# A change to a kernel

A Trainium2 kernel in raw Bass. Each change is traced through the code before it is run; then its result is given, and at the end why.

## The inputs

From the reference program:

~~~python
D_MODEL = 1024
BATCH = 1
SEQ = 512
DEPTH = 1
CHUNK = 64
D_MIX = D_MODEL
HEAD_DIM = 64
ATT_WIDTH = 3 * D_MIX // 8
ATT_HEADS = ATT_WIDTH // HEAD_DIM
ATT_PAST_CHUNKS = 8
ATT_BAND = (ATT_PAST_CHUNKS + 1) * CHUNK
REL_CLIP = 128
ML_WIDTH = 3 * D_MIX // 8
ML_HEADS = ML_WIDTH // HEAD_DIM
CONV_WIDTH = 4
GLA_WIDTH = D_MIX - ATT_WIDTH - ML_WIDTH
GLA_HEADS = 4
GLA_DV = GLA_WIDTH // GLA_HEADS
GLA_DK = GLA_DV // 2
GLA_KW = GLA_HEADS * GLA_DK
GLA_RANK = 16
GLA_TAU = 16.0
IN_SPLITS = (ATT_WIDTH, ATT_WIDTH, ATT_WIDTH, ATT_WIDTH,
             ML_WIDTH, ML_WIDTH, ML_WIDTH, ML_WIDTH, ML_HEADS, ML_HEADS, ML_WIDTH,
             GLA_KW, GLA_KW, GLA_WIDTH, GLA_RANK, GLA_WIDTH)
D_IN = sum(IN_SPLITS)
EPS = 1e-6
NEG = -1e30
MLA_HEADS = 8
QK_NOPE_DIM = 64
QK_ROPE_DIM = 32
QK_HEAD_DIM = QK_NOPE_DIM + QK_ROPE_DIM
V_HEAD_DIM = 64
Q_LORA_RANK = 256
KV_LORA_RANK = 128
ROPE_THETA = 10000.0
Q_BLOCK = 128
MLA_OUT = MLA_HEADS * V_HEAD_DIM
RWKV_HEADS = 8
def setup_inputs(seed=0):
    out = dict(first_inputs(seed))
    for name, value in second_inputs(seed + 1).items():
        if name != "x":
            out[name + "_2"] = value
    return out
def setup_inputs(seed=0):
    import zlib
    import numpy as np
    out = dict(_drawn_inputs(seed))
    spreads = {}
    factors = {'b_alpha': 2.772,
     'rel_bias': 7.004,
     'q_norm_g_2': 3.966,
     'kv_norm_g_2': 3.301,
     'mla_out_g_2': 4.472,
     'rwkv_w2_2': 8.0,
     'rwkv_a0_2': 4.002,
     'rwkv_a2_2': 4.034,
     'rwkv_k_k_2': 8.0,
     'rwkv_k_a_2': 5.991,
     'rwkv_gn_g_2': 6.605,
     'rwkv_gn_b_2': 7.302,
     'router_b_2': 3.964,
     'exp_b1_2': 8.0,
     'exp_b2_2': 6.427,
     'ln2_g_2': 2.809,
     'ln2_b_2': 2.863}
    for name, (base, spread) in spreads.items():
        noise = np.random.default_rng([zlib.crc32(name.encode()), seed]).standard_normal(out[name].shape)
        drawn = base * np.exp(spread * noise) if base else spread * noise
        out[name] = __import__('jax').numpy.asarray(drawn.astype(out[name].dtype))
    for name, factor in factors.items():
        out[name] = (out[name] * factor).astype(out[name].dtype)
    return out
~~~

## The kernel

This version passes the check below. Parts that the changes do not touch are left out, as marked.

~~~python
import math
from contextlib import ExitStack
import concourse.bass as bass
import concourse.mybir as mybir
import numpy as np
ALU = mybir.AluOpType
ACT = mybir.ActivationFunctionType
AX = mybir.AxisListType
F32 = mybir.dt.float32
BF16 = mybir.dt.bfloat16
F32R = mybir.dt.float32r
I32 = mybir.dt.int32
U32 = mybir.dt.uint32
P = 128
SEQ = 512
D = 1024
TT = SEQ // P
# ... lines 18 to 35 left out
QL, KVL, ROPE, NOPE, VD = 256, 128, 32, 64, 64
QK = NOPE + ROPE
NH = 8
MLA_IN = QL + KVL + ROPE
RW = 512
RH = 8
RP = RH // 2
# ... lines 43 to 47 left out
E = 32
TOPK = 4
# ... lines 50 to 58 left out
RSLOT = 2048
# ... lines 60 to 63 left out
        self.sem = nc.alloc_semaphore(name=name)
# ... lines 65 to 72 left out
        self.sem = nc.alloc_semaphore(name=name)
# ... lines 74 to 78 left out
class Core:
    def __init__(self, nc, ctx):
        self.nc = nc
        self.ctx = ctx
        self.banks = ctx.enter_context(nc.psum_tensor("banks", [P, NBANK, 512], F32))
        self.far = ExitStack()
        self.x = ctx.enter_context(nc.sbuf_tensor("x_tokens", [P, TT, D], F32))
        self.ident = ctx.enter_context(nc.sbuf_tensor("ident", [P, P], F32))
# ... lines 87 to 113 left out
class Carve:
    def __init__(self, flat):
        self.flat = flat
        self.at = 0
    def __call__(self, *shape):
        n = 1
        for d in shape:
            n *= d
        piece = self.flat[:, self.at:self.at + n]
        self.at += n
        assert self.at <= self.flat.shape[1], self.at
        if len(shape) == 1:
            return piece
        names = " ".join("abcde"[i] for i in range(len(shape)))
        sizes = {"abcde"[i]: d for i, d in enumerate(shape[1:], 1)}
        return piece.rearrange(f"p ({names}) -> p {names}", **sizes)
# ... lines 130 to 133 left out
def projection(c, name, loads, units, beside=None, split=None, under_way=0):
# ... lines 135 to 151 left out
    with nc.Block(name) as block:
        @block.sync
        def _(sp):
            for g, (dst, src, free_after) in enumerate(loads):
# ... lines 156 to 162 left out
                sp.dma_start(dst, src).then_inc(landed[g % RING].sem, 16)
# ... lines 164 to 188 left out
        def make_parts(engine, who, g):
            if who == "act":
# ... lines 191 to 193 left out
                nc.scalar.activation(split["part"](0, g), split["raw"](g), ACT.Copy).then_inc(c.high_parts.sem, 1)
# ... lines 195 to 223 left out
def turned(c, name, src, dst, tiles, evac):
    nc = c.nc
    with nc.Block(name) as block:
        @block.tensor
        def _(pe):
            for f in range(tiles):
                if f >= NBANK:
                    copied_by = c.act_done if f % 2 else c.dve_done
                    pe.wait_ge(copied_by.sem, copied_by.at((f - NBANK) // 2 + 1))
                for t in range(TT):
                    last = nc.tensor.transpose(c.banks[:, f % NBANK, t * P:(t + 1) * P], src(t, f), c.ident[:])
                last.then_inc(c.products.sem, 1)
        @block.scalar
        def _(act):
            for f in range(1, tiles, 2):
                act.wait_ge(c.products.sem, c.products.at(f + 1))
                evac("act", f, dst(f), c.banks[:, f % NBANK, :]).then_inc(c.act_done.sem, 1)
        @block.vector
        def _(dve):
            for f in range(0, tiles, 2):
                dve.wait_ge(c.products.sem, c.products.at(f + 1))
                evac("dve", f, dst(f), c.banks[:, f % NBANK, :]).then_inc(c.dve_done.sem, 1)
    c.products.passed(tiles)
    c.act_done.passed(tiles // 2)
    c.dve_done.passed((tiles + 1) // 2)
def turned_parts(c, name, src, parts, tiles, gain=None, loads=()):
    nc = c.nc
    assert tiles <= NBANK
    with nc.Block(name) as block:
        @block.sync
        def _(sp):
            for g, (dst, src_dram, _) in enumerate(loads):
                sp.dma_start(dst, src_dram).then_inc(c.landed[g].sem, 16)
# ... lines 257 to 279 left out
def mixers(c, A, mod, b1_parts, unused_rows, y, vec, rows_in):
# ... lines 281 to 283 left out
    def own(name, step=1):
        signals.append(Signal(nc, "mix_" + name, step))
        return signals[-1]
# ... lines 287 to 303 left out
    RAWS, PLACES, ROW = 2, 3, 32
    gates_at, cols_at = first[2], first[3] + 2
    tile_at = [cols_at + 6 + 2 * t for t in range(TT)]
    units = [(h, j) for h in range(H) for j in range(TT)]
# ... lines 308 to 359 left out
    with ExitStack() as ctx:
        def sb(name, shape, dt=F32):
            return ctx.enter_context(nc.sbuf_tensor(name, shape, dt))
# ... lines 363 to 396 left out
        diff, into, outof, carry = (sb(name, [P, TT]) for name in ("gla_diff", "gla_into", "gla_outof", "gla_carry"))
# ... lines 398 to 412 left out
        with nc.Block("mixers") as block:
# ... lines 414 to 696 left out
            def _(act):
# ... lines 698 to 700 left out
                def high(n):
# ... lines 702 to 709 left out
                    nc.scalar.activation(parts[:, n % PLACES, 0, :, 0:width[g]], raw[:, n % RAWS, :, 0:width[g]],
                                         ACT.Copy).then_inc(hi_ready.sem, 1)
                def copied(dst, src, scale=1.0):
                    return nc.scalar.activation(dst, src, ACT.Copy, scale=scale)
# ... lines 714 to 758 left out
                def exps():
# ... lines 760 to 765 left out
                    nc.scalar.activation(outof[:], diff[:], ACT.Exp, scale=1.0 / TAU).then_inc(exps_done.sem, 1)
                def gla_take(t):
                    act.wait_ge(go_ready.sem, t + 1)
                    copied(y_gla[:, t, :], c.banks[:, 7, 0:GW]).then_inc(go_taken.sem, 1)
# ... lines 770 to 773 left out
                def ml_take(h):
# ... lines 775 to 777 left out
                    copied(den[:, :, h], o[:, :, HD]).then_inc(mo_taken.sem, 1)
# ... lines 779 to 784 left out
                def att_copy(i):
# ... lines 786 to 789 left out
                    copied(pT[:, i % 2, 0:(t + 1) * P], c.banks[:, 6, 0:(t + 1) * P]).then_inc(at_copied.sem, 1)
# ... lines 791 to 794 left out
                for t in range(TT):
# ... lines 796 to 798 left out
                    nc.scalar.activation(y[:, t, :], c.x[:, t, :], ACT.Copy, scale=stat[:, 1, t:t + 1]).then_inc(normed.sem, 1)
                high(0)
                act.wait_ge(g_in.sem, 16)
                for f in range(DT):
                    act.wait_ge(turned_in.sem, f + 1)
                    nc.scalar.activation(hn[:, 0, f, :], c.banks[:, f, :], ACT.Copy, scale=g_col[:, f:f + 1]).then_inc(hn_hi.sem, 1)
# ... lines 805 to 807 left out
                for m in range(stop_at):
# ... lines 809 to 814 left out
                    if m == gates_at + 1:
                        act.wait_ge(g_turned.sem, 1)
                        copied(rank, c.banks[0:RANK, 4, :]).then_inc(rank_ready.sem, 1)
# ... lines 818 to 1103 left out
def copied(c):
    nc = c.nc
    def evac(who, f, dst, src):
        if who == "act":
            return nc.scalar.activation(dst, src, ACT.Copy)
        return nc.vector.tensor_copy(dst, src)
    return evac
def spread(v, n):
    return v.unsqueeze(1).broadcast_to([P, n, v.shape[-1]])
def joined(c, name, weights, h, vec, before, after, done_with):
# ... lines 1114 to 1116 left out
    def own(signal, step=1):
        signals.append(Signal(nc, name + "_" + signal, step))
        return signals[-1]
    rows_in = before["rows_in"] if entering else own("rows_in", 16)
    RAWS, OUT = 3, 8
    pieces = OUT + (4 if entering else 0)
    landed = [own(f"weights_{i}_in", 16) for i in range(RAWS)]
    x_in, kept, router_in = [own(f"x_{t}_in", 16) for t in range(TT)], own("tiles_kept"), own("router_in", 16)
# ... lines 1125 to 1137 left out
    with ExitStack() as ctx:
        def sb(what, shape, dt=F32):
            return ctx.enter_context(nc.sbuf_tensor(name + "_" + what, shape, dt))
# ... lines 1141 to 1147 left out
        with nc.Block(name) as block:
            @block.gpsimd
            def _(pool):
                nc.clear_and_free_semaphores(done_with)
                if not entering:
                    for i, row_of in enumerate(before["rows"]):
                        pool.dma_start(vec[:, i, :], over_partitions(row_of, D)).then_inc(rows_in.sem, 16)
                    for dst, src in before["final"]:
                        pool.dma_start(dst, src).then_inc(c.final_loaded.sem, 16)
# ... lines 1157 to 1160 left out
            def _(sp):
                def load(n):
# ... lines 1163 to 1165 left out
                    if n < OUT:
                        dst, src = raw[:, n % RAWS, :, :], w_src[:, 2 * kp:2 * kp + 2, half(q)]
                    else:
                        dst, src = raw[:, n % RAWS, :, 0:MLA_IN], after["weights"][:, 2 * kp:2 * kp + 2, 0:MLA_IN]
                    sp.dma_start(dst, src).then_inc(landed[n % RAWS].sem, 16)
# ... lines 1171 to 1174 left out
                if not entering:
                    for dst, src in after["loads"]:
                        sp.dma_start(dst, src).then_inc(router_in.sem, 16)
                    for t in range(TT):
                        sp.wait_ge(made.sem, 2 * t + 2)
                        sp.dma_start(after["rows"][:, t, :], h[:, t, :]).then_inc(c.rows_stored.sem, 16)
                        if t >= 1:
                            sp.wait_ge(kept.sem, t)
                            sp.dma_start(after["sums"][:, t - 1, :], c.x[:, t - 1, :]).then_inc(c.sums_stored.sem, 16)
                    sp.wait_ge(kept.sem, TT)
# ... lines 1185 to 1257 left out
            def _(act):
                def high_y(f):
                    act.wait_ge(y_turned.sem, f + 1)
                    nc.scalar.activation(yT[:, 0, f, :], c.banks[:, f, :], ACT.Copy).then_inc(y_hi.sem, 1)
                def high_w(n):
# ... lines 1263 to 1266 left out
                    nc.scalar.activation(parts[:, n % OUT, 0, :, 0:w], raw[:, n % RAWS, :, 0:w], ACT.Copy).then_inc(w_hi.sem, 1)
# ... lines 1268 to 1273 left out
                def high_h(t):
                    for b in range(2):
                        act.wait_ge(h_turned.sem, 2 * t + b + 1)
                        if entering:
                            dst = after["hT"][:, 0, 4 * b:4 * b + 4, tile(t)]
                        else:
                            dst = after["hT"][:, 4 * b:4 * b + 4, tile(t)]
                        nc.scalar.activation(dst, fours(c.banks[:, 4 + b, :]), ACT.Copy).then_inc((h_hi if entering else h_lo).sem, 1)
# ... lines 1282 to 1284 left out
                def take_latents(t):
                    act.wait_ge(last_ready.sem, t + 1)
                    nc.scalar.activation(after["lat"][:, t, :], c.banks[:, 6 + t % 2, 0:MLA_IN], ACT.Copy).then_inc(last_taken.sem, 1)
# ... lines 1288 to 1311 left out
            def _(dve):
# ... lines 1313 to 1377 left out
                def keep_x(t):
# ... lines 1379 to 1382 left out
                    scaled(c.x, wide, t, slice(0, D), shift).then_inc(kept.sem, 1)
# ... lines 1384 to 1405 left out
def hybrid_then_moe(nc, A, out):
    with ExitStack() as ctx:
# ... lines 1408 to 1416 left out
        with ExitStack() as entry:
# ... lines 1418 to 1420 left out
            hT = c.far.enter_context(nc.sbuf_tensor("hT_parts", [P, 2, DT, SEQ], F32R, side="right"))
# ... lines 1422 to 1427 left out
        raw = raw_free.enter_context(nc.sbuf_tensor("rwkv_raw", [P, RWKV_IN // P * SEQ], F32))
        small = rwkv_small(nc, raw_free)
        with ExitStack() as heads:
            qT = heads.enter_context(nc.sbuf_tensor("mla_qT", [QK, NH, SEQ], F32))
            kT = heads.enter_context(nc.sbuf_tensor("mla_kT", [QK, NH, SEQ], F32))
            v_tok = heads.enter_context(nc.sbuf_tensor("mla_v", [P, TT, NH * VD], F32))
# ... lines 1434 to 1437 left out
            kept = rwkv_kept(c.far.enter_context(nc.sbuf_tensor("rwkv_kept", [P, 3 * RSLOT + 3 * RSLOT], F32, side="right"))[:])
# ... lines 1439 to 1451 left out
def second_projection(c, A, hT, lat, raw, qT, kT, v_tok, flat, later, done_with):
    nc = c.nc
    signals = []
    def own(signal, step=1):
        signals.append(Signal(nc, "second_" + signal, step))
        return signals[-1]
# ... lines 1458 to 1463 left out
    RAWS, PLACES = 2, 3
# ... lines 1465 to 1492 left out
    with ExitStack() as ctx:
        def sb(what, shape, dt=F32):
            return ctx.enter_context(nc.sbuf_tensor("second_" + what, shape, dt))
# ... lines 1496 to 1510 left out
        with nc.Block("second_projection") as block:
# ... lines 1512 to 1530 left out
            def _(pool):
# ... lines 1532 to 1539 left out
                for place, source in later:
                    pool.dma_start(place, source, **slow).then_inc(c.loaded.sem, 16)
# ... lines 1542 to 1606 left out
            def _(act):
                def high(n):
# ... lines 1609 to 1617 left out
                    nc.scalar.activation(parts[:, n % PLACES, 0, :, 0:width], landing[:, n % RAWS, :, 0:width],
                                         ACT.Copy).then_inc(hi_ready.sem, 1)
# ... lines 1620 to 1633 left out
                def take(u):
# ... lines 1635 to 1648 left out
                    else:
                        dst = kT if what == "key" else qT
# ... lines 1651 to 1677 left out
            def _(dve):
# ... lines 1679 to 1723 left out
                def take(u):
# ... lines 1725 to 1730 left out
                    elif what == "value":
                        v.tensor_copy(v_tok[:, i, :], bank).then_inc(by_dve.sem, 1)
# ... lines 1733 to 1743 left out
                    else:
                        dst = kT if what == "key" else qT
# ... lines 1746 to 1792 left out
def rwkv_small(nc, ctx):
    def sb(name, shape):
        return ctx.enter_context(nc.sbuf_tensor(name, shape, F32))
    return dict(into=sb("rwkv_into", [P, RP, TT]), outof=sb("rwkv_outof", [P, RP, TT]), bonus=sb("rwkv_bonus", [P, TT, RH]),
                bd=sb("pair_blocks", [P, P]), g2=sb("rwkv_g2", [P, RW]), cols=sb("rwkv_cols", [P, 6, RP]),
# ... lines 1798 to 1813 left out
    return dict(ar=w(RP, TT, 2, P), bT=w(RP, SEQ), kT=w(RP, SEQ), inverse=w(TT, RH, P))
def attend_and_prepare(c, raw, qT, kT, v_tok, mix, small, kept, done_with):
    nc = c.nc
    signals = []
    def own(name, step=1):
        signals.append(Signal(nc, "prepare_" + name, step))
        return signals[-1]
# ... lines 1821 to 1824 left out
    ar, bT, kT_w = kept["ar"], kept["bT"], kept["kT"]
    into, outof, bonus, bd, wa2, stat = (small[name][:] for name in ("into", "outof", "bonus", "bd", "wa2", "stat"))
# ... lines 1827 to 1836 left out
    units = [(h, t) for t in order for h in range(NH)]
# ... lines 1838 to 1851 left out
    with ExitStack() as ctx:
        def sb(name, shape, **at):
            return ctx.enter_context(nc.sbuf_tensor(name, shape, F32, **at))
# ... lines 1855 to 1858 left out
        mask, ones_of, norm = sb("causal_bias", [P, SEQ]), sb("pair_select", [P, 2]), sb("kk_norms", [P, TT, RH])
        with nc.Block("attend_and_prepare") as block:
            @block.gpsimd
            def _(pool):
# ... lines 1863 to 1892 left out
                for f in range(RP):
                    pool.wait_ge(normed.sem, f + 1)
                    g.tensor_tensor(bT[:, f, :], kk[:, f, :], a[:, f, :], ALU.mult).then_inc(ka_ready.sem, 1)
# ... lines 1896 to 1902 left out
            def _(pe):
# ... lines 1904 to 1917 left out
                def out(i):
# ... lines 1919 to 1923 left out
                    for b in range(t + 1):
                        last = nc.tensor.matmul(c.banks[:, 4 + g % 2, h * VD:(h + 1) * VD], pT[:, i % 2, tile(b)],
                                                v_tok[:, b, h * VD:(h + 1) * VD], start=(b == 0), stop=(b == t))
# ... lines 1927 to 1942 left out
                def turn_inverses():
                    pe.wait_ge(inv_ready.sem, 1)
                    for t in range(TT):
                        last = nc.tensor.transpose(c.banks[0:RH, 7, tile(t)], norm[:, t, :], c.ident[:])
# ... lines 1947 to 1982 left out
            def _(act):
                def copy(i):
# ... lines 1985 to 1988 left out
                    nc.scalar.activation(pT[:, i % 2, 0:w], c.banks[:, 2 + i % 2, 0:w], ACT.Copy).then_inc(copied_p.sem, 1)
# ... lines 1990 to 1994 left out
                def growing(f):
# ... lines 1996 to 1999 left out
                    nc.scalar.activation(ar[:, f, :, 1, :], by_tile(F[:, f, :]), ACT.Exp, scale=DECAY).then_inc(ar_in.sem, 1)
# ... lines 2001 to 2012 left out
                for i in range(n + 2):
# ... lines 2014 to 2021 left out
                    if i == 14:
                        nc.scalar.activation(into, into, ACT.Exp, scale=DECAY)
                        nc.scalar.activation(outof, outof, ACT.Exp, scale=DECAY)
# ... lines 2025 to 2027 left out
            def _(dve):
                v = nc.vector
                def hide(i):
# ... lines 2031 to 2036 left out
                    v.tensor_tensor_reduce(out=s[:, i % 3, 0:w], in0=c.banks[:, i % 2, 0:w], in1=mask[:, SEQ - w:SEQ], scale=-1.0,
# ... lines 2038 to 2052 left out
                def cumulate(f):
# ... lines 2054 to 2058 left out
                    v.tensor_copy(into[:, f, :], F_t[:, :, MID])
                    v.tensor_tensor(outof[:, f, :], F_t[:, :, P - 1], F_t[:, :, MID], ALU.subtract).then_inc(scanned.sem, 1)
# ... lines 2061 to 2076 left out
                def minus_kk(f):
# ... lines 2078 to 2080 left out
                    v.scalar_tensor_tensor(out=ar[:, f, :, 0, :], in0=by_tile(kk[:, f, :]), scalar=-1.0, in1=by_tile(e[:, f, :]),
                                           op0=ALU.mult, op1=ALU.mult)
                def scale_b(f):
                    dve.wait_ge(ka_ready.sem, f + 1)
                    dve.wait_ge(F_in.sem, f + 1)
                    v.tensor_tensor(bT[:, f, :], bT[:, f, :], F[:, f, :], ALU.mult)
# ... lines 2087 to 2118 left out
    return [signal.sem for signal in signals]
def rwkv(c, A, raw, mix, small, kept, flat):
    nc = c.nc
    p = raw[:].rearrange("p (f s) -> p f s", f=RWKV_IN // P)
    v, gate_in = p[:, 2 * RP:3 * RP, :], p[:, 3 * RP + 1, :]
# ... lines 2124 to 2143 stand in the diff
        signals.append(Signal(nc, "rwkv_" + name, step))
        return signals[-1]
    nt = work(TT, RH, P)
    X0 = work(TT, RH, P)
    bc_mat = work(TT, RH, P)
    staged = free(2, RH, P)
    kv_mat = free(2, 2, 4, P)
    scale = Carve(staged.rearrange("p a h s -> p (a h s)"))
    scale_next, rhs = scale(TT - 1, RP, P), scale(RW)
    state = Carve(kv_mat.rearrange("p a k h s -> p (a k h s)"))(TT - 1, RP, P)
    B, S = 4, 32
    from_blocks = nc.dram_tensor("rwkv_blocks_in", [P, S * S], F32).ap()
    to_rows = nc.dram_tensor("rwkv_blocks_out", [P, S * S], F32).ap()
    units = 2 * TT
    step_of = lambda i: (i // 2, i % 2)
    b_ready, b_masked, b_raw = own("b_products_ready"), own("b_products_masked"), own("blocks_staged")
    blocks_out, blocks_in = [own(f"blocks_of_tile_{t}_out", 16) for t in range(TT)], own("blocks_in", 16)
# ... lines 2161 to 2166 stand in the diff
    scales, rhs_ready, rhs_added, u_ready, u_copied = (own("scales_ready"), own("rhs_ready"), own("rhs_added"), own("u_ready"),
                                                       own("u_copied"))
    s_ready, carried, o_ready, o_added = own("s_ready"), own("carried"), own("o_ready"), own("o_added")
    gains_in, g_ready, g_taken, g_scaled = own("norm_rows_in", 16), own("gates_ready"), own("gates_taken"), own("gates_scaled")
    variances, roots, gated = own("head_variances"), own("head_roots"), own("rows_gated")
    scale_row = bT.rearrange("p f s -> p (f s)").rearrange("p (t n) -> p t n", t=TT)
    shift_row = kT.rearrange("p f s -> p (f s)").rearrange("p (t n) -> p t n", t=TT)
# ... lines 2174 to 2179 left out
    with ExitStack() as ctx:
# ... lines 2181 to 2186 left out
        gains = gate["places"]
        s_head, r_head = ctx.enter_context(nc.sbuf_tensor("head_sums", [P, TT, RH], F32)), ctx.enter_context(
            nc.sbuf_tensor("head_roots", [P, TT, RH], F32))
        y = NB[:].rearrange("p a b -> p (a b)").rearrange("p (r h s) -> p r h s", r=2, h=4)
        u = XTB[:].rearrange("p a b -> p (a b)").rearrange("p (r n) -> p r n", r=2)
        with nc.Block("rwkv_core") as block:
            @block.sync
            def _(sp):
                for i, row in enumerate(gate["gains"]):
# ... lines 2196 to 2205 left out
                sp.wait_ge(solved.sem, 1)
# ... lines 2207 to 2209 left out
                for t in range(TT):
                    for b in range(B):
                        rows = slice(S * b, S * b + S)
                        sp.dma_start(inverse[rows, t, :, rows], to_rows[S * b + RH * t:S * b + RH * (t + 1), :].rearrange(
                            "h (i c) -> i h c", i=S)).then_inc(inv_in[t].sem, 16)
            @block.gpsimd
            def _(pool):
# ... lines 2217 to 2222 left out
                nc.gpsimd.memset(inverse, 0.0)
                nc.gpsimd.memset(z, 0.0)
                nc.gpsimd.memset(xa, 0.0).then_inc(x_cleared.sem, 1)
                for t in range(TT):
                    place, root = latent["rows"](t), latent["roots"][:, t:t + 1].broadcast_to([P, NH * VD])
                    c.pool(pool, nc.gpsimd.tensor_tensor(place, place, root, ALU.mult))
                    nc.gpsimd.tensor_tensor(place, place, latent["gains"], ALU.mult)
                pool.wait_ge(solved.sem, 1)
                for t in range(TT - 1):
                    along = lambda x, at: x[:, :, at:at + 1].broadcast_to([P, RP, P])
                    c.pool(pool, nc.gpsimd.tensor_tensor(scale_next[:, t], bd[:].unsqueeze(1).broadcast_to([P, RP, P]),
                                                         along(outof, t), ALU.mult))
                    nc.gpsimd.tensor_tensor(scale_next[:, t], scale_next[:, t], along(into, t + 1), ALU.mult).then_inc(scales.sem, 1)
                pool.wait_ge(gains_in.sem, 32)
                for t in range(TT):
                    pool.wait_ge(g_taken.sem, t + 1)
                    c.pool(pool, nc.gpsimd.tensor_tensor(by_head(shift_row[:, t]), by_head(v_tok[:, t]),
                                                         gate["bonus"][:, t, :].unsqueeze(2).broadcast_to([P, RH, 64]), ALU.mult))
# ... lines 2241 to 2244 left out
            def _(pe):
                for i in range(units):
                    t, q = step_of(i)
                    s = slice(t * P, (t + 1) * P)
                    if i >= 4:
                        pe.wait_ge(b_masked.sem, i - 3)
                    for h, f, j, n in heads_of(q):
                        both = ar[rows_of(j), f, t, :, :].rearrange("p k s -> p (k s)")
# ... lines 2253 to 2259 stand in the diff
                        if i < 3:
                            pe.wait_ge(b_masked.sem, 5 + i)
                        else:
                            pe.wait_ge(k_masked.sem, i - 2)
                        for h, f, j, n in heads_of(q):
                            both = ar[rows_of(j), f, t, :, :].rearrange("p k s -> p (k s)")
# ... lines 2266 to 2277 stand in the diff
                            v = v_tok[:, t, h * 64:(h + 1) * 64]
                            nc.tensor.matmul(c.banks[:, 6, h * 64:(h + 1) * 64], kv_mat[:, g % 2, 0, n, :], v, start=True, stop=True)
                            last = nc.tensor.matmul(c.banks[:, 7, h * 64:(h + 1) * 64], kv_mat[:, g % 2, 1, n, :], v,
                                                    start=True, stop=True)
                        last.then_inc(mv_done.sem, 1)
                cur = lambda t, f: state[:, t - 1, f, :]
                def outputs(t):
# ... lines 2285 to 2287 left out
                    for f in range(RP):
                        for j in range(2):
                            h = 2 * f + j
                            out = c.banks[:, 7, h * 64:(h + 1) * 64]
                            if t >= 1:
                                nc.tensor.matmul(out, ar[:, f, t, 1, :], cur(t, f)[:, j * 64:(j + 1) * 64], start=True, stop=False)
# ... lines 2294 to 2300 stand in the diff
                pe.wait_ge(mv_copied.sem, TT)
                for i in range(-2, units + 5):
                    if i + 2 < units:
                        g, q = step_of(i + 2)
# ... lines 2305 to 2308 left out
                        for h, f, j, n in heads_of(q):
                            last = nc.tensor.transpose(c.banks[:, 6 + i % 2, n * P:(n + 1) * P], inverse[:, g, h, :], c.ident[:])
# ... lines 2311 to 2314 left out
                    if i >= 7 and i % 2 == 1 and t < TT:
# ... lines 2316 to 2318 left out
                        for f in range(RP):
                            last = nc.tensor.matmul(c.banks[:, 5, f * P:(f + 1) * P], ar[:, f, t, 0, :], cur(t, f), start=True, stop=True)
                        last.then_inc(rhs_ready.sem, 1)
                    if i < units:
# ... lines 2323 to 2328 left out
                        for h, f, j, n in heads_of(q):
                            last = nc.tensor.matmul(c.banks[:, 0, n * P:(n + 1) * P], nt[:, g, h, :], X0[:, g, h, :], start=True, stop=True)
                        last.then_inc(y_ready.sem, 1)
                    if 1 <= i <= units:
# ... lines 2333 to 2336 left out
                        for h, f, j, n in heads_of(q):
                            nc.tensor.matmul(c.banks[:, 1, n * P:(n + 1) * P], y[:, (i - 1) % 2, n, :], inverse[:, g, h, :],
                                             start=True, stop=True)
                            last = nc.tensor.matmul(c.banks[:, 2, n * 64:(n + 1) * 64], inverse[:, g, h, :],
# ... lines 2341 to 2351 left out
                    if 3 <= i <= units + 2:
# ... lines 2353 to 2356 left out
                        for h, f, j, n in heads_of(q):
                            last = nc.tensor.matmul(c.banks[:, 4, n * 64:(n + 1) * 64], z[:, (i - 3) % 2, n, :],
                                                    inverse[:, g, h, 64:P], start=True, stop=True)
                        last.then_inc(j_ready.sem, 1)
                    if i >= 5 and i % 2 == 1 and t < TT:
# ... lines 2362 to 2365 left out
                        for h in range(RH):
                            source = m0v[:, 0, :] if t == 0 else rhs
                            last = nc.tensor.matmul(c.banks[:, 5, h * 64:(h + 1) * 64], inverse[:, t, h, :],
                                                    source[:, h * 64:(h + 1) * 64], start=True, stop=True)
                        last.then_inc(u_ready.sem, 1)
                    if i >= 6 and i % 2 == 0 and (i - 6) // 2 < TT - 1:
# ... lines 2372 to 2375 left out
                        for f in range(RP):
                            out, s = c.banks[:, 6, f * P:(f + 1) * P], slice(f * P, (f + 1) * P)
                            nc.tensor.matmul(out, k_tok[:, t, s], v_tok[:, t, s], start=True, stop=False)
                            last = nc.tensor.matmul(out, b_tok[:, t, s], u[:, t % 2, s], start=False, stop=True)
# ... lines 2380 to 2384 left out
            def _(act):
                for i in range(units):
                    t, q = step_of(i)
                    act.wait_ge(b_ready.sem, i + 1)
                    if t >= 2:
# ... lines 2390 to 2395 stand in the diff
                    nc.scalar.activation(o_part[:, t, :], c.banks[:, 7, :], ACT.Copy).then_inc(mv_copied.sem, 1)
                def root(t):
                    act.wait_ge(variances.sem, t + 1)
                    nc.scalar.activation(r_head[:, t, :], s_head[:, t, :], ACT.Sqrt).then_inc(roots.sem, 1)
                for t in range(TT):
                    mv(t)
                for t in range(TT):
                    act.wait_ge(g_ready.sem, t + 1)
                    nc.scalar.activation(scale_row[:, t, :], c.banks[:, t, :], ACT.Copy).then_inc(g_taken.sem, 1)
                for i in range(-2, units + 5):
                    if i + 2 < units:
                        g, q = step_of(i + 2)
                        act.wait_ge(x0_turned.sem, i + 3)
                        nc.scalar.activation(X0[:, g, 4 * q:4 * q + 4, :], flat_heads(c.banks[:, 6 + i % 2, :]), ACT.Copy).then_inc(x0_copied.sem, 1)
                    if i < 0:
                        continue
                    if i < units:
# ... lines 2413 to 2415 left out
                        nc.scalar.activation(y[:, i % 2], flat_heads(c.banks[:, 0, :]), ACT.Copy).then_inc(y_copied.sem, 1)
                    if 2 <= i <= units + 1:
# ... lines 2418 to 2420 left out
                        nc.scalar.activation(z[64:P, i % 2, :, 0:64], flat_heads(c.banks[64:P, 3, 0:256]), ACT.Copy).then_inc(z_copied.sem, 1)
                    if 3 <= i <= units + 2:
                        g, q = step_of(i - 3)
                        act.wait_ge(j_ready.sem, i - 2)
                        nc.scalar.activation(inverse[0:64, g, 4 * q:4 * q + 4, 64:P], flat_heads(c.banks[0:64, 4, 0:256]),
                                             ACT.Copy).then_inc(j_copied.sem, 1)
                    t = (i - 5) // 2
                    if i >= 5 and i % 2 == 1 and t < TT:
# ... lines 2429 to 2431 left out
                        nc.scalar.activation(u[:, t % 2, :], c.banks[:, 5, :], ACT.Copy).then_inc(u_copied.sem, 1)
# ... lines 2433 to 2437 left out
            def _(dve):
                dve.wait_ge(c.masks.sem, c.masks.at(1))
                for i in range(units):
# ... lines 2441 to 2444 left out
                    nc.vector.tensor_tensor(by_pair(bc_mat[:, t, 4 * q:4 * q + 4, :]), pair[:, :, :, 1, :], four(c.upper[:]),
                                            ALU.mult).then_inc(b_masked.sem, 1)
                def mask(i):
                    dve.wait_ge(k_ready.sem, i + 1)
                    if i >= 2:
                        dve.wait_ge(mv_done.sem, i - 1)
# ... lines 2451 to 2457 stand in the diff
                for i in range(S - 1):
                    n, m = i + 1, S - 1 - i
                    product = tmp[:, 0:n * m].rearrange("p (a b) -> p a b", a=n)
                    place = XTB[:, 0:n, i + 1:S]
                    c.dve(dve, nc.vector.tensor_tensor(product, NB[:, i, i + 1:S].unsqueeze(1).broadcast_to([P, n, m]),
                                                       XTB[:, 0:n, i].unsqueeze(2).broadcast_to([P, n, m]), ALU.mult))
                    last = nc.vector.tensor_tensor(place, place, product, ALU.add)
                    if i < S - 2:
# ... lines 2466 to 2473 stand in the diff
                    c.dve(dve, nc.vector.tensor_reduce(sums, o, AX.X, ALU.add))
                    c.dve(dve, nc.vector.scalar_tensor_tensor(out=o, in0=sums.unsqueeze(2).broadcast_to([P, RH, 64]),
                                                              scalar=-1.0 / 64, in1=o, op0=ALU.mult, op1=ALU.add))
                    c.dve(dve, nc.vector.tensor_tensor(square, m0v[:, t, :], m0v[:, t, :], ALU.mult))
                    c.dve(dve, nc.vector.tensor_reduce(sums, by_head(square), AX.X, ALU.add))
                    nc.vector.tensor_scalar(sums, sums, 1.0 / 64, GN_EPS, ALU.mult, ALU.add).then_inc(variances.sem, 1)
                def gate_rows(t):
                    dve.wait_ge(roots.sem, t + 1)
                    o, place = by_head(m0v[:, t, :]), o_part[:, t, :]
# ... lines 2483 to 2485 left out
                    c.dve(dve, nc.vector.tensor_tensor(place, m0v[:, t, :], scale_row[:, t, :], ALU.mult))
                    nc.vector.tensor_tensor(place, place, shift_row[:, t, :], ALU.add).then_inc(gated.sem, 1)
                dve.wait_ge(x_cleared.sem, 1)
                for i in range(units + 5):
                    t = (i - 5) // 2
                    if i >= 7 and i % 2 == 1 and t < TT:
# ... lines 2492 to 2494 left out
                        nc.vector.tensor_tensor(rhs, c.banks[:, 5, :], m0v[:, t, :], ALU.add).then_inc(rhs_added.sem, 1)
# ... lines 2496 to 2498 left out
                    if 1 <= i <= units:
                        g, q = step_of(i - 1)
                        XT = inverse[:, g, 4 * q:4 * q + 4, :]
# ... lines 2502 to 2504 left out
                        nc.vector.tensor_tensor(xa[0:64, (i - 1) % 2], flat_heads(c.banks[0:64, 2, 0:256]),
                                                X0[0:64, g, 4 * q:4 * q + 4, 0:64], ALU.add)
# ... lines 2507 to 2511 left out
                    if i >= 6 and i % 2 == 0 and (i - 6) // 2 < TT - 1:
                        t = (i - 6) // 2
                        nxt = state[:, t]
# ... lines 2515 to 2519 left out
                        else:
                            c.dve(dve, nc.vector.tensor_tensor(nxt, product, state[:, t - 1], ALU.add))
# ... lines 2522 to 2525 left out
                    if i >= 8 and i % 2 == 0:
                        t = (i - 8) // 2
                        dve.wait_ge(o_ready.sem, t + 1)
                        nc.vector.tensor_tensor(m0v[:, t, :], o_part[:, t, :], c.banks[:, 7, :], ALU.add).then_inc(o_added.sem, 1)
# ... lines 2530 to 2533 left out
                nc.vector.tensor_tensor(m0v[:, TT - 1, :], o_part[:, TT - 1, :], c.banks[:, 7, :], ALU.add).then_inc(o_added.sem, 1)
# ... lines 2535 to 2539 left out
def mixed(c, A, h, h_rows, sums, part, final, bias2, rb, done_with):
    nc = c.nc
    with ExitStack() as ctx:
        hT = ctx.enter_context(nc.sbuf_tensor("hT2", [P, DT, SEQ], F32))
# ... lines 2544 to 2557 left out
    c.raw = c.far.enter_context(nc.sbuf_tensor("expert_weights", [P, RAW, RSLOT], F32, side="right"))
# ... lines 2559 to 2568 left out
def experts(c, A, h, h_rows, bias_rows, sums, gates, slots, plan, vec, out, gates_T, bias2, rb, done_with):
    nc = c.nc
    HALF = FF // 2
    with ExitStack() as ctx:
        def sb(name, shape, dt=F32):
            return ctx.enter_context(nc.sbuf_tensor(name, shape, dt))
# ... lines 2575 to 2584 left out
        work = sb("route_work", [P, 2 * TT * TOPK * E])
        room = Carve(work[:])
        hot, gated_hot = room(TT, TOPK, E), room(TT, TOPK, E)
        room = Carve(work[:])
        last_gates = room(TT, P)
        before_blk = room(EXTRA, E)[0:1]
        own_slots = Carve(c.x[:, 1, :])(2, TT, P)
# ... lines 2592 to 2603 left out
        own = lambda name, step=1: Signal(nc, name, step)
# ... lines 2605 to 2607 left out
        half_turned, turned_x, turned_u = own("half_rows_turned"), own("rows_turned"), own("u_turned")
# ... lines 2609 to 2621 left out
        row_total, less_mean, square_total, inverse = (sb("row_total", [P, TT]), sb("less_mean", [P, TT]),
# ... lines 2623 to 2645 left out
        with nc.Block("experts") as block:
# ... lines 2647 to 2753 left out
            def _(pe):
# ... lines 2755 to 2820 left out
                def turn_gates():
                    pe.wait_ge(gates_ready.sem, 1)
                    nc.tensor.transpose(c.banks[:, 7, 0:P], dense[:].rearrange("p t e -> p (t e)"), c.ident[:]).then_inc(gates_turned.sem, 1)
# ... lines 2824 to 3071 left out
            def _(act):
                def high(ch, s, landed, later, place=None):
# ... lines 3074 to 3076 left out
                    nc.scalar.activation(w_hi[:, ch % SPLIT, :], c.raw[:, ch % RAW if place is None else place, :], ACT.Copy).then_inc(hi_ready.sem, 1)
# ... lines 3078 to 3082 left out
                def high_rows(i):
                    act.wait_ge(turned_x.sem, 1 + i)
                    nc.scalar.activation(x_hi[:], turned_bank, ACT.Copy).then_inc(x_hi_in.sem, 1)
                def high_first_rows(i, bank, half):
# ... lines 3087 to 3089 left out
                    nc.scalar.activation(x_hi[:, ks, :], bank[:, ks, :], ACT.Copy).then_inc(done.sem, 1)
                def high_u(i):
                    act.wait_ge(turned_u.sem, 1 + i)
                    nc.scalar.activation(u_hi[:], turned_bank, ACT.Copy).then_inc(u_hi_in.sem, 1)
# ... lines 3094 to 3100 left out
                nc.scalar.activation(gates_T[:], c.banks[:, 7, 0:P], ACT.Copy).then_inc(gates_copied.sem, 1)
# ... lines 3102 to 3120 left out
                nc.scalar.activation(last_gates_T[:].rearrange("p t s -> p (t s)"), c.banks[:, 6, :], ACT.Copy).then_inc(last_copied.sem, 1)
# ... lines 3122 to 3172 left out
~~~

## The check

Each version is built for the chip and then run in the instruction-level simulator with its race detector on. The run must end, and the outputs must be finite and agree with the reference within bounds. A version can fail by a data race, a semaphore race, a deadlock, NaN or inf, wrong values, a read of memory that it has not written, or a refusal by the build. The simulator fills memory that was never written with NaN and refuses most reads of bytes that still belong to an earlier tile. The race detector takes semaphore waits and drains, with what follows from them, as order. Queue order serves between TensorE's matmuls and transposes, except in the row-tile case below; on another engine it does not order a compute instruction's write after an earlier compute instruction's read, whatever the distance. It also counts as data races, when nothing orders them, two engines on one PSUM bank and 32-partition quadrant, reads included; two matmuls from different row tiles of one tiling mode into one bank and quadrant; and two Pool instructions in which different Q7 cores both read or both write the same 16 partitions, the cores being counted from each operand's start partition. A wait on an engine's compute instruction covers its earlier compute instructions. Most reads of SBUF or PSUM bytes last written under another tensor's name are refused, padding included.

## Change 1, to the kernel above

~~~diff
--- before.py
+++ after.py
@@ -2124,20 +2124,15 @@
     with ExitStack() as ctx:
         tok = ctx.enter_context(nc.sbuf_tensor("rwkv_tok", [P, 3, TT, RW], F32))
         v_tok, b_tok, k_tok = tok[:, 0], tok[:, 1], tok[:, 2]
-        def token_rows(name, x, dst):
-            turned(c, name, lambda s, f: x[:, s, f * P:(f + 1) * P], lambda f: dst[:, f, :], TT, copied(c))
-        token_rows("turn_values", v, v_tok)
-        token_rows("turn_b", kept["bT"], b_tok)
-        token_rows("turn_k", kept["kT"], k_tok)
         free = Carve(raw[:, 0:3 * RP * SEQ])
         o_tok = free(TT, RW)
         rows = lambda name: over_partitions(A[name].rearrange("a n -> (a n)"), RW)
         gate = dict(inputs=gate_in, weights=small["g2"], bonus=small["bonus"], gains=(rows("rwkv_gn_g_2"), rows("rwkv_gn_b_2")),
                     places=(small["wa2"][:], p[:, 3 * RP, :]))
         latent = dict(rows=lambda t: mix[:, t, 0:NH * VD], roots=small["stat"][:, 1, :], gains=small["out_g"][:])
-        return rwkv_core(c, kept["ar"], kept["bT"], kept["kT"], kept["inverse"], v_tok, b_tok, k_tok, small["into"], small["outof"],
+        return rwkv_core(c, kept["ar"], kept["bT"], kept["kT"], v, kept["inverse"], v_tok, b_tok, k_tok, small["into"], small["outof"],
                          small["bd"], mix[:, :, D - RW:D], o_tok, free, Carve(flat), gate, latent)
-def rwkv_core(c, ar, bT, kT, inverse, v_tok, b_tok, k_tok, into, outof, bd, o_part, m0v, free, work, gate, latent):
+def rwkv_core(c, ar, bT, kT, vT, inverse, v_tok, b_tok, k_tok, into, outof, bd, o_part, m0v, free, work, gate, latent):
     nc = c.nc
     signals = []
     def own(name, step=1):
@@ -2161,6 +2156,7 @@
     cleared, x_cleared = own("block_inverse_cleared"), own("inverses_cleared")
     solved, x0_turned, x0_copied = own("blocks_solved"), own("x0_turned"), own("x0_copied")
     inv_out, inv_in = own("block_inverses_out", 16), [own(f"block_inverses_of_tile_{t}_in", 16) for t in range(TT)]
+    rows_turned, rows_copied = own("token_rows_turned"), own("token_rows_copied")
     k_ready, k_masked, mv_done, mv_copied = own("k_products_ready"), own("k_products_masked"), own("mv_done"), own("mv_copied")
     y_ready, y_copied, x_ready, x_taken = own("y_ready"), own("y_copied"), own("x_ready"), own("x_taken")
     z_ready, z_copied, j_ready, j_copied = own("z_ready"), own("z_copied"), own("join_ready"), own("join_copied")
@@ -2253,7 +2249,16 @@
                         last = nc.tensor.matmul(c.banks[:, 2 * (i % 4) + j, (n // 2) * 2 * P:(n // 2 + 1) * 2 * P],
                                                 bT[rows_of(j), f, s], both, start=True, stop=True)
                     last.then_inc(b_ready.sem, 1)
-                for i in range(units + 1):
+                def turn_rows(n):
+                    source, t = (vT, bT, kT)[n // TT], n % TT
+                    if n == 0:
+                        pe.wait_ge(b_masked.sem, units)
+                    if n >= 2:
+                        pe.wait_ge(rows_copied.sem, n - 1)
+                    for f in range(RP):
+                        last = nc.tensor.transpose(c.banks[:, 6 + n % 2, f * P:(f + 1) * P], source[:, f, t * P:(t + 1) * P], c.ident[:])
+                    last.then_inc(rows_turned.sem, 1)
+                for i in range(units + 2):
                     if i < units:
                         t, q = step_of(i)
                         s = slice(t * P, (t + 1) * P)
@@ -2266,12 +2271,15 @@
                             last = nc.tensor.matmul(c.banks[:, 2 * (i % 3) + j, (n // 2) * 2 * P:(n // 2 + 1) * 2 * P],
                                                     kT[rows_of(j), f, s], both, start=True, stop=True)
                         last.then_inc(k_ready.sem, 1)
-                    if i >= 1:
-                        g = i - 1
+                    if i == 2:
+                        for n in range(3 * TT):
+                            turn_rows(n)
+                    if i >= 2:
+                        g = i - 2
                         t, q = step_of(g)
                         pe.wait_ge(k_masked.sem, g + 1)
                         if g == 0:
-                            pe.wait_ge(b_masked.sem, units)
+                            pe.wait_ge(rows_copied.sem, 3 * TT)
                         elif q == 0:
                             pe.wait_ge(mv_copied.sem, t)
                         for h, f, j, n in heads_of(q):
@@ -2294,7 +2302,7 @@
                             last = nc.tensor.matmul(out, bc_mat[:, t, h, :], u[:, t % 2, h * 64:(h + 1) * 64], start=(t == 0),
                                                     stop=True)
                     last.then_inc(o_ready.sem, 1)
-                pe.wait_ge(k_masked.sem, units)
+                pe.wait_ge(solved.sem, 1)
                 for t in range(TT):
                     nc.tensor.matmul(c.banks[:, t, :], gate["inputs"][:, t * P:(t + 1) * P], gate["weights"][:], start=True,
                                      stop=True).then_inc(g_ready.sem, 1)
@@ -2390,6 +2398,10 @@
                         act.wait_ge(blocks_out[t - 2].sem, 16 * B)
                     pair = c.banks[:, 2 * (i % 4):2 * (i % 4) + 2, :].rearrange("p j (m k s) -> p m j k s", m=2, k=2)
                     nc.scalar.activation(by_pair(staged[:, t % 2, 4 * q:4 * q + 4, :]), pair[:, :, :, 0, :], ACT.Copy).then_inc(b_raw.sem, 1)
+                for n in range(3 * TT):
+                    dst, t = (v_tok, b_tok, k_tok)[n // TT], n % TT
+                    act.wait_ge(rows_turned.sem, n + 1)
+                    nc.scalar.activation(dst[:, t, :], c.banks[:, 6 + n % 2, :], ACT.Copy).then_inc(rows_copied.sem, 1)
                 def mv(t):
                     act.wait_ge(mv_done.sem, 2 * t + 2)
                     nc.scalar.activation(m0v[:, t, :], c.banks[:, 6, :], ACT.Copy)
@@ -2451,7 +2463,7 @@
                     pair = c.banks[:, 2 * (i % 3):2 * (i % 3) + 2, :].rearrange("p j (m k s) -> p m j k s", m=2, k=2)
                     nc.vector.tensor_tensor(by_pair(kv_mat[:, i % 2, 0]), pair[:, :, :, 0, :], four(c.upper_strict[:]), ALU.mult)
                     nc.vector.tensor_tensor(by_pair(kv_mat[:, i % 2, 1]), pair[:, :, :, 1, :], four(c.upper[:]), ALU.mult).then_inc(k_masked.sem, 1)
-                for i in range(3):
+                for i in range(2):
                     mask(i)
                 dve.wait_ge(cleared.sem, 1)
                 dve.wait_ge(blocks_in.sem, 16)
@@ -2466,8 +2478,8 @@
                         c.dve(dve, last)
                     else:
                         last.then_inc(solved.sem, 1)
-                    if i % 6 == 5:
-                        mask(3 + i // 6)
+                    if i % 3 == 2 and i < 18:
+                        mask(2 + i // 3)
                 def spread_of(t):
                     o, square = by_head(m0v[:, t, :]), X0[:, t].rearrange("p h s -> p (h s)")[:, 0:RW]
                     sums = s_head[:, t, :]
~~~

### Trace

1. The hunks, in order.
- `rwkv`: the three `token_rows` blocks go (values, b, k, each a `turned` block over 4 tiles). `v`, a view of `raw`, is passed on as `vT`.
- `rwkv_core` signature: gains `vT`.
- Signals: `rows_turned` and `rows_copied` are new, step 1.
- PE: `turn_rows(n)` for n = 0..11 reads `vT`, `bT`, `kT` and writes banks 6 and 7. The k loop grows to `units + 2`. The mv step lags by 2 and its first wait becomes `rows_copied` at 12.
- PE, before the gates: the wait on `k_masked` at 8 becomes a wait on `solved` at 1.
- ACT: 12 copies from banks 6/7 into `v_tok`, `b_tok`, `k_tok`, after the `staged` copies.
- DVE: two masks before the solve instead of three; the rest run at i = 2, 5, .., 17.

2. Mask count on DVE. `for i in range(2)` gives masks 0 and 1. In the solve, `if i % 3 == 2 and i < 18` fires at i = 2, 5, 8, 11, 14, 17 with `mask(2 + i // 3)` = 2, 3, 4, 5, 6, 7. That is eight in all, equal to `units = 2 * TT = 8`. The count closes.

3. Can the PE loop and the masks stall each other?
- PE trips 0 and 1 issue k products 0 and 1 after `b_masked` 5 and 6. Trip 2 issues product 2 after `b_masked` 7, then the 12 turns, then mv for g = 0 after `k_masked` 1 and `rows_copied` 12.
- Trip 3 issues product 3 after `k_masked` 1 and mv 1 after `k_masked` 2. Trip 4 issues product 4 after `k_masked` 2, then mv 2 after `k_masked` 3.
- `mask(2)` waits for `k_ready` 3 and `mv_done` 1, both already supplied by trip 2.
- Trip 9 does mv 7 after `k_masked` 8; `mask(7)` waits for `k_ready` 8 (trip 7) and `mv_done` 6 (g = 5, trip 7).
- DVE enters the solve after `blocks_in`, which depends on the `staged` copies that ACT makes before any row copy. No printed wait closes a cycle.

4. Banks of the turns. K products use banks `2 * (i % 3) + j`, so 0..5; the turns use `6 + n % 2`. Turn n ≥ 2 waits for `rows_copied` at n - 1, and the copy that raises it to n - 1 is that of turn n - 2, the last user of the same bank. At n = 2 the count is 1; at n = 11 it is 10. B products 3 and 7 also used banks 6 and 7; `pe.wait_ge(b_masked.sem, units)` covers the DVE reads. ACT's `staged` read of that bank is ordered through a DVE wait only if one stands in left-out lines 2441 to 2444. Mv then waits for all 12 copies before writing banks 6 and 7.

5. New destinations. ACT writes all 12 slices of `tok` before mv reads `v_tok` behind `rows_copied` 12. Pool's read of `v_tok` waits for `g_taken`, and that ACT instruction follows the row copies on ACT, so the wait covers them. PE reads `b_tok` and `k_tok` after its own wait. A transpose to PSUM and an ACT copy of PSUM to SBUF are legal placements. These points close.

6. The changed gate wait. `solved` comes from the DVE instruction at i = 30, after `mask(7)` at i = 17, so it covers every mask's read of banks 0..3. ACT later overwrites `scale_row`, a view of `bT`, only after `g_ready`, which follows the turns on PE. Pool's `shift_row` over `kT` waits for `g_taken`. These orders hold too.

7. The sources. The old blocks turned `v` before the `rwkv_core` block began; now `vT` is read inside it. Is its memory still untouched by then? `v` is `p[:, 2 * RP:3 * RP, :]` with RP = 4 and SEQ = 512, so it is rows 8..11 of `raw`: columns 4096 to 6143 per partition.
- `free = Carve(raw[:, 0:3 * RP * SEQ])` covers columns 0 to 6143, the values included.
- `o_tok = free(TT, RW)` takes 4 × 512 = 2048: columns 0..2047.
- `staged = free(2, RH, P)` takes 2 × 8 × 128 = 2048: columns 2048..4095.
- `kv_mat = free(2, 2, 4, P)` takes 2 × 2 × 4 × 128 = 2048: columns 4096..6143.

So `kv_mat` lies exactly on `vT`. `m0v` and `staged` do not.

8. Who writes `kv_mat`, and when? `mask(0)` writes `kv_mat[:, 0, 0]` and `kv_mat[:, 0, 1]`: columns 4096..5119, which are `vT` f = 0 and 1. `mask(1)` writes 5120..6143, f = 2 and 3. Turn 0 reads `source[:, f, 0:128]` for f = 0..3, columns 4096..4223, 4608..4735, 5120..5247 and 5632..5759. All four slices are inside what masks 0 and 1 overwrite; turns 1 to 3 read the rest.

9. Does anything order these two? On DVE, `mask(0)` waits for `dve.wait_ge(k_ready.sem, i + 1)`, i.e. k product 0, which PE issues before any turn. The other wait, on `mv_done`, starts only at i = 2. No printed DVE wait names `rows_turned` or `rows_copied`. On PE, the turns wait for `b_masked` at 8, raised by the DVE loop in front of the masks, and never for `k_masked` before turn 0. Thus no path runs from the turns to masks 0 and 1, nor back. The Trainium skill's architecture overview says that engines run in parallel and synchronise only through semaphores, and calls unsynchronised access to the same memory a hazard.

10. Could the lines around the mask hide an order? `mask` is printed whole across the listing and the hunk context, from the `k_ready` wait to the `kv_mat` writes: the hunk starts at line 2451, directly after the printed `mv_done` wait. The lead-in is the `b_masked` loop, whose left-out lines come before its last increment; a wait there on turns would block `b_masked` 8, which the turns need. So they cannot supply the order.

11. Weighing. Masks 0 and 1 on DVE write the values while PE transposes them, without order on any schedule. `mask(0)` may start after k product 0, while PE still has products 1 and 2 to do, so mask products would probably stand in for values and the output would also be wrong. The race detector meets the conflict first. Counts, banks and the new row buffers otherwise hold as far as printed. The forecast is a data race on `raw` columns 4096..6143 between DVE's `kv_mat` writes and PE's `vT` reads.

Verdict before the run: it fails with a data race (chance of passing: 3 in 100).

### Result

The version failed with a data race.

~~~text
RaceCondition: Single-core race (core 0)
READ(rwkv_raw) without proper synchronization with prior op WRITE(rwkv_raw) which is DVE instruction #658, but this READ is only synchronized with DVE instructions through #657.
Prior Instruction I-6582 : DVE TensorTensor wait:S[rwkv_k_products_ready]>=1 out=[dt.float32@rwkv_raw_set+4096:[[7168, 128], [1, 512]]] in=[dt.float32@banks_set:[[4096, 128], [256, 2], [512, 2], [1, 128]], dt.float32@upper_strict_set:[[128, 128], [0, 2], [0, 2], [1, 128]]] op=AluOpType.mult 
Current Instruction I-5815 :  PE Matmult wait:S[rwkv_b_products_masked]>=8 out=[dt.float32@banks_set+3072:[[4096, 128], [1, 128]]] in=[dt.float32@ident_set:[[128, 128], [1, 128]], dt.float32@rwkv_raw_set+4096:[[7168, 128], [1, 128]]] start_tensor_calc=True stop_tensor_calc=True is_transpose=True tile_size=(128, 128) tile_position=(0, 0) 
~~~

## Trying a fix

Steps 7 to 9 found this: DVE #658, waiting only for `rwkv_k_products_ready` 1, writes `rwkv_raw` from 4096 in `mask(0)`, while PE turn 0 reads it behind `rwkv_b_products_masked` 8. Both masks must follow all four value turns; DVE needs `rows_turned` at `TT` first.

~~~diff
--- before.py
+++ after.py
@@ -2464,4 +2464,5 @@
                     nc.vector.tensor_tensor(by_pair(kv_mat[:, i % 2, 0]), pair[:, :, :, 0, :], four(c.upper_strict[:]), ALU.mult)
                     nc.vector.tensor_tensor(by_pair(kv_mat[:, i % 2, 1]), pair[:, :, :, 1, :], four(c.upper[:]), ALU.mult).then_inc(k_masked.sem, 1)
+                dve.wait_ge(rows_turned.sem, TT)
                 for i in range(2):
                     mask(i)
~~~

Turns 0 to 3 are the only reads of `vT`; the wait covers them before either half of `kv_mat` is written. No cycle is visible: PE reaches those turns after `b_masked` 8, which DVE has already raised, and before any `k_masked` wait, and ACT's row copies wait for no mask. The turns of `bT` and `kT` are unaffected. The main risk left is an ACT read of banks 6 and 7 that the left-out lines would have to order. Chance of passing: 88 in 100.

The patched version passed the check.

The pass confirms that the new DVE wait orders the value turns before `mask(0)` and `mask(1)` and closes no cycle; no chip ran it. It cures the fault and keeps every part of the change. It gives up the overlap of k masks 0 and 1, and of the solve behind them, with those turns. Issuing turns 0 to 3 ahead of k product 0 on PE would let the masks' `k_ready` wait supply the order.

## Why change 1 failed

An overwrite by another engine needs a path of waits from every read of the old contents, as do any two accesses by different engines to the same bytes of which at least one is a write. Before the change, the `turn_values` block had read the values before the `rwkv_core` block began, so `kv_mat` could take their place in `raw`.

The values could be wrong on a chip too: the Trainium skill's architecture page has engines synchronise only through semaphores, so masked products could be transposed as values. This was not run on one.

The trace in hindsight. The forecast was right. Steps 7 to 9 decided it and hold.

Step 4 left open whether DVE waits for ACT's `staged` read of banks 6 and 7, in left-out lines. The patched version keeps the same turns into those banks, so its pass shows that the checker finds an order there. It likewise supports the mask counts of step 2, the gate wait of step 6 and, with one DVE wait added, the wait chain of step 3. The wrong values that step 11 calls probable were not seen: the failing run reports the race and no output.

To carry over. When a read of a buffer moves from an earlier block into one where that buffer's columns are carved up again, compute the column range of each carved piece and find a path of waits from the moved read to the first write of every piece that overlaps it.
